# A change to a kernel

A Trainium2 kernel in Tile. Each change is traced through the code before it is run; then its result is given, and at the end why.

## The inputs

From the reference program:

~~~python
D_MODEL = 1024
BATCH = 1
SEQ = 256
DEPTH = 1
HEAD_DIM = 64
BRANCH_HEADS = 6
BRANCH_WIDTH = BRANCH_HEADS * HEAD_DIM
N_BRANCH = 5
MOBA_BLOCK = 256
MOBA_TOPK = 3
MOBA_QCHUNK = 64
DILATED_GROUPS = ((128, 1), (512, 4), (2048, 16))
N_DIL_GROUPS = 3
BAND = 128
FOX_BLOCK = 128
GDN_CHUNK = 64
CONV_K = 4
MEM_LEN = 256
MEM_HEADS = 4
MEM_HEAD_DIM = BRANCH_WIDTH // MEM_HEADS
A_QKV = 3 * BRANCH_WIDTH
B_QK = 2 * N_DIL_GROUPS * BRANCH_WIDTH
B_V = BRANCH_WIDTH
C_QKV = 3 * BRANCH_WIDTH
C_F = BRANCH_HEADS
D_QKV = 3 * BRANCH_WIDTH
D_BETA = BRANCH_HEADS
D_DECAY = BRANCH_HEADS
E_Q = BRANCH_WIDTH
Z_W = N_BRANCH * BRANCH_WIDTH
MERGE_W = N_BRANCH * D_MODEL
IN_SPLIT_SIZES = (A_QKV, B_QK, B_V, C_QKV, C_F, D_QKV, D_BETA, D_DECAY, E_Q, Z_W, MERGE_W)
D_IN = A_QKV + B_QK + B_V + C_QKV + C_F + D_QKV + D_BETA + D_DECAY + E_Q + Z_W + MERGE_W
DEEPNORM_ALPHA = (2 * DEPTH) ** 0.25
DEEPNORM_BETA = (8 * DEPTH) ** -0.25
NEG = -1e30
LN_EPS = 1e-5
RMS_EPS = 1e-6
def setup_inputs(seed: int = 0) -> dict:
    key = jax.random.key(seed)
    ks = jax.random.split(key, 16)
    nrm = jax.random.normal
    x = nrm(ks[0], (BATCH, SEQ, D_MODEL), jnp.float32)
    mem = nrm(ks[1], (BATCH, MEM_LEN, D_MODEL), jnp.float32)
    mem_ln_g = 1.0 + 0.02 * nrm(ks[2], (D_MODEL,), jnp.float32)
    mem_ln_b = 0.02 * nrm(ks[3], (D_MODEL,), jnp.float32)
    w_in = nrm(ks[4], (DEPTH, D_MODEL, D_IN), jnp.float32) * D_MODEL ** -0.5
    b_in = 0.02 * nrm(ks[5], (DEPTH, D_IN), jnp.float32)
    conv_w = nrm(ks[6], (DEPTH, CONV_K, D_QKV), jnp.float32) * CONV_K ** -0.5
    a_log = jnp.log(jax.random.uniform(ks[7], (DEPTH, BRANCH_HEADS), jnp.float32, 1.0, 16.0))
    dt = jnp.exp(jax.random.uniform(ks[8], (DEPTH, BRANCH_HEADS), jnp.float32, np.log(1e-3), np.log(1e-1)))
    dt_bias = dt + jnp.log(-jnp.expm1(-dt))
    gdn_norm_w = 1.0 + 0.02 * nrm(ks[9], (DEPTH, HEAD_DIM), jnp.float32)
    w_mem_kv = nrm(ks[10], (DEPTH, D_MODEL, 2 * BRANCH_WIDTH), jnp.float32) * D_MODEL ** -0.5
    w_branch = nrm(ks[11], (DEPTH, N_BRANCH, BRANCH_WIDTH, D_MODEL), jnp.float32) * (BRANCH_WIDTH ** -0.5 * DEEPNORM_BETA)
    w_out = nrm(ks[12], (DEPTH, D_MODEL, D_MODEL), jnp.float32) * (D_MODEL ** -0.5 * DEEPNORM_BETA)
    ln_g = 1.0 + 0.02 * nrm(ks[13], (DEPTH, D_MODEL), jnp.float32)
    ln_b = 0.02 * nrm(ks[14], (DEPTH, D_MODEL), jnp.float32)
    return {'x': x, 'mem': mem, 'mem_ln_g': mem_ln_g, 'mem_ln_b': mem_ln_b, 'w_in': w_in, 'b_in': b_in, 'conv_w': conv_w, 'a_log': a_log, 'dt_bias': dt_bias, 'gdn_norm_w': gdn_norm_w, 'w_mem_kv': w_mem_kv, 'w_branch': w_branch, 'w_out': w_out, 'ln_g': ln_g, 'ln_b': ln_b}
def setup_inputs(seed=0):
    import zlib
    import numpy as np
    out = dict(_drawn_inputs(seed))
    spreads = {}
    factors = {'mem': 5.7,
     'mem_ln_g': 8.0,
     'mem_ln_b': 24.464,
     'b_in': 8.0,
     'a_log': 2.93,
     'gdn_norm_w': 64.0,
     'w_mem_kv': 5.579,
     'ln_g': 7.523,
     'ln_b': 7.871}
    for name, (base, spread) in spreads.items():
        noise = np.random.default_rng([zlib.crc32(name.encode()), seed]).standard_normal(out[name].shape)
        drawn = base * np.exp(spread * noise) if base else spread * noise
        out[name] = jnp.asarray(drawn.astype(out[name].dtype))
    for name, factor in factors.items():
        out[name] = (out[name] * factor).astype(out[name].dtype)
    return out
~~~

## The kernel

This version passes the check below. Parts that the changes do not touch are left out, as marked.

~~~python
from contextlib import ExitStack
import numpy as np
import concourse.bass as bass
import concourse.tile as tile
from concourse import mybir
from concourse._compat import with_exitstack
F32 = mybir.dt.float32
F32R = mybir.dt.float32r
AF = mybir.ActivationFunctionType
ALU = mybir.AluOpType
AX = mybir.AxisListType
P = 128
S = 256
D = 1024
KD = 8
BW = 384
H = 6
HD = 64
NB = 5
BIG = 1.0e30
ALPHA = 2.0 ** 0.25
LN_EPS = 1e-5
RMS_EPS = 1e-6
MAGIC = 1.5 * 2.0 ** 17
QSCALE = {"cq": -0.125, "aq": -0.125, "bq0": -0.125, "bq1": -0.125, "bq2": -0.125, "eq": 96.0 ** -0.5}
ORDER = ("dk dq cq dv ck zc av za ak zd aq bq0 bk0 bk2 bq1 merge_a bk1 bv"
         " merge_c zb bq2 ze eq mk mv merge_d merge_b merge_e").split()
MERGES = [n for n in ORDER if n.startswith("merge")]
STREAMS = "base c levels solve b a gate_d cross norm".split()
LIVES = 2, 2, 1, 2
SIDE, GAP, LD, SA, NRAW, NHI = 3, 1, 4, 1, 7, 3
CW, WARM, NPR, FINE, LATE = 6, 7, 7, 1, 4
FM = (["dq", "dk", "dv", "zc", "cq", "ck", "za", "aq", "ak", "zb"]
      + ["bq0", "bk0", "bq1", "bk1", "bq2", "bk2", "ze", "eq", "mk", "zd"])
TM = ["av", "bv", "mv"]
BR = {"a": 0, "b": 1, "c": 2, "d": 3, "e": 4}
C_ID, C_TRI, C_ONE, C_LO, C_MA, C_MG1, C_MG2, C_MG3 = (
    0, 128, 256, 384, 385, 769, 1153, 1537)
C_N = 1921
def _consts():
    i = np.arange(P)
    c = np.zeros((P, C_N), np.float32)
    c[:, C_ID:C_ID + P] = np.eye(P)
    c[:, C_TRI:C_TRI + P] = i[:, None] <= i[None, :]
    c[:, C_ONE:C_ONE + P] = 1.0
    def mask(ok):
        m = np.where(ok, 0.0, BIG)
        return np.concatenate([m[:P, :P], m[P:, :]], axis=1)
# ... lines 49 to 57 left out
def kernel_body(ctx: ExitStack, tc: tile.TileContext, T: dict, out: bass.AP):
    nc = tc.nc
    cpool = ctx.enter_context(tc.tile_pool(name="cpool", bufs=1))
    wpool = ctx.enter_context(tc.tile_pool(name="wpool", bufs=3))
    f3 = ctx.enter_context(tc.tile_pool(name="f3", bufs=16))
    big = ctx.enter_context(tc.tile_pool(name="big", bufs=2))
    sp = ctx.enter_context(tc.tile_pool(name="sp", bufs=4))
    ps = ctx.enter_context(tc.tile_pool(name="ps", bufs=2, space=bass.MemoryType.PSUM))
    dr = ctx.enter_context(tc.tile_pool(name="dr", bufs=1, space=bass.MemoryType.DRAM))
    V_, A_, PE, G_ = nc.vector, nc.scalar, nc.tensor, nc.gpsimd
    keep = tc.keep_in_program_order
    uid = [0]
    def nm(s):
        uid[0] += 1
        return f"{s}_{uid[0]}"
    def bigt(shape, dt=F32):
        return big.tile(shape, dt, tag="big", name=nm("big"))
    def f3t(dt=F32, shape=(P, 3, S)):
        return f3.tile(list(shape), dt, tag="f3", name=nm("f3"))
    def spt(tag, shape, dt=F32, bufs=None):
        return sp.tile(list(shape), dt, tag=tag, name=nm(tag), bufs=bufs)
    def ct(name, shape, dt=F32):
        return cpool.tile(list(shape), dt, name=name)
    def pst(tag, shape, bufs):
        return ps.tile(list(shape), F32, tag=tag, name=nm(tag), bufs=bufs)
    def mmps(shape=(P, S)):
        return pst("mm", shape, 3)
    def lgps():
        return pst("lg", (P, 2, 512), 2)
    def avps(shape):
        return pst("av", shape, 1)
    def split(hi, lo, src):
        A_.activation(hi, src, AF.Copy)
        V_.tensor_tensor(lo, src, hi.bitcast(F32), op=ALU.subtract)
    def mm3(pt, lh, ll, rh, rl, first, last, pin=False):
        for l, r, start, stop in ((lh, rh, first, False), (lh, rl, False, False), (ll, rh, False, last)):
            ins = PE.matmul(pt, l, r, start=start, stop=stop)
            if pin:
                tc.keep_in_program_order(ins)
    def together(*products):
        for pt, l, r, start, stop in products:
            PE.matmul(pt, l, r, start=start, stop=stop)
    HR = (slice(0, 64), slice(64, 128))
    xhi, xlo = ct("xhi", (P, KD, S), F32R), ct("xlo", (P, KD, S), F32R)
    cst = ct("cst", (P, C_N))
# ... lines 103 to 106 left out
    yacc = ct("yacc", (P, KD, S))
    sc, fg, ngt, beta = ct("sc", (P, 2, 18)), ct("fg", (P, 2, 18)), ct("ngt", (P, 2, 18)), ct("beta", (P, 2, 6))
    R = {}
    def K(o, n=P):
        return cst[:, o:o + n]
    ident = K(C_ID)
    def b_col(name, m):
        i = FM.index(name) * 3 + m
        return bcol[:, i:i + 1]
    units = []
    class Unit:
        def __init__(self, src, n, chunks, after=None, before=None, parts=1):
            self.src, self.n, self.chunks, self.after, self.before = src, n, chunks, after, before
            self.parts = [slice(i * n // parts, (i + 1) * n // parts) for i in range(parts)]
        def load(self):
            self.r = wpool.tile([P, 1024], F32, tag="raw", name=nm("raw"), bufs=NRAW)
            for i, p in enumerate(self.parts):
                if self.before is not None:
                    self.before[0](i, len(self.parts))
                nc.sync.dma_start(self.r[:, p], self.src[:, p])
        def split(self):
            self.h = wpool.tile([P, 1024], F32R, tag="hi", name=nm("hi"), bufs=NHI)
            self.l = wpool.tile([P, 1024], F32R, tag="lo", name=nm("lo"), bufs=NHI)
            for i, p in enumerate(self.parts):
                if self.before is not None:
                    self.before[1](i, len(self.parts))
                split(self.h[:, p], self.l[:, p], self.r[:, p])
    def need(name):
        while name is not None and name not in done:
            assert side
            tick[0] += 1
            stepper(side, SIDE)
    def fm_unit(src, evac, a=None):
        st = {}
        def chunk(u, k0, k1):
            if k0 == 0:
                need(a)
                st["p"] = mmps()
            ahi, alo = (xhi, xlo) if a is None else (R["mhi"], R["mlo"])
            h, l = (t[:, :u.n].rearrange("p (k c) -> p k c", k=KD) for t in (u.h, u.l))
            for k in range(k0, k1):
                mm3(st["p"], h[:, k], l[:, k], ahi[:, k], alo[:, k], k == 0, k == KD - 1)
        units.append(Unit(src, 1024, [lambda u: chunk(u, 0, 3), lambda u: chunk(u, 3, 6), lambda u: chunk(u, 6, 8)],
                          lambda: evac(st["p"])))
    def fm_block(name, evac, a=None):
        w = T["wf"][FM.index(name)]
        for m in range(3):
            fm_unit(w[:, m * 1024:(m + 1) * 1024], lambda p, m=m: evac(p, m, b_col(name, m)), a)
    def tm_block(w, n, evac, a=None, before=None):
# ... lines 156 to 165 left out
        def after():
            for t in range(2):
                evac(st["p"][t], t)
        for i in range(4):
            units.append(Unit(w[:, i * 2 * n:(i + 1) * 2 * n], 2 * n,
                              [lambda u, i=i: chunk(u, i, 0), lambda u, i=i: chunk(u, i, 1)],
                              after if i == 3 else None,
                              None if before is None else [lambda j, n, i=i, f=f: f(i, j, n) for f in before],
                              2 if before is not None and i < FINE else 1))
    done = set()
    held = [0]
    side = []
    def flag(name):
        done.add(name)
    tick, ready = [0], {}
    def stepper(gens, n, force=False):
        k = 0
        for g in list(gens):
            if k == n:
                break
            if not force and ready.get(id(g), 0) > tick[0]:
                continue
            try:
                d = next(g)
                if d is not False:
                    k += 1
                    ready[id(g)] = tick[0] + (GAP if d is None else d)
            except StopIteration:
                gens.remove(g)
    def wait(*names):
        while not all(n in done for n in names):
            yield False
    xraw = {}
    def load_x(i, j, n):
        if i % 2 == 0 and j == 0:
            xraw["t"] = wpool.tile([P, 4, S], F32, tag="raw", name=nm("raw"), bufs=NRAW)
        w = 2 // n
        o = 2 * i + w * j
        xraw[i, j] = xraw["t"][:, o % 4:o % 4 + w]
        nc.sync.dma_start(xraw[i, j], T["xT"][:, o:o + w])
    def split_x(i, j, n):
        w = 2 // n
        o = 2 * i + w * j
        split(xhi[:, o:o + w], xlo[:, o:o + w], xraw[i, j])
# ... lines 210 to 219 left out
    def consts():
# ... lines 221 to 227 left out
        flag("consts")
    zero = ct("zero", (P, 512), mybir.dt.bfloat16)
    V_.memset(zero, 0.0)
    wup = lgps()
    for _ in range(WARM):
        PE.matmul(wup[:, 0], zero[:, 0:P], zero, start=True, stop=True)
    def scalars():
        yield from wait("sc")
        nc.sync.dma_start(cst[:, C_MA:], T["cst"][:, C_MA:])
        nc.sync.dma_start(gnw, T["gnw"])
        nc.sync.dma_start(mgb, T["mgb"])
        nc.sync.dma_start(vb, T["vb"].to_broadcast([P, 2, BW]))
        V_.tensor_scalar(cwh, cw, 0.5, None, op0=ALU.mult)
        hb = bcol[:, 3 * len(FM):]
        V_.tensor_scalar(hb, hb, 0.5, None, op0=ALU.mult)
        for n, f in [("z" + i, 0.5) for i in BR] + list(QSCALE.items()):
            i = FM.index(n) * 3
            V_.tensor_scalar(bcol[:, i:i + 3], bcol[:, i:i + 3], f, None, op0=ALU.mult)
        flag("bias")
        yield
        a, lp = ct("a", (P, 2, 12)), ct("lp", (P, 2, 12))
        e, s1, s2, ea = ct("e", (P, 24)), ct("s1", (P, 24)), ct("s2", (P, 24)), ct("ea", (P, 6))
        for t in range(2):
            V_.tensor_scalar(a[:, t, 0:6], sc[:, t, 0:6], -1.0, None, op0=ALU.mult)
            V_.tensor_tensor(a[:, t, 6:12], sc[:, t, 6:12], adt[:, 6:12], op=ALU.add)
        af, lpf = a.rearrange("p t c -> p (t c)"), lp.rearrange("p t c -> p (t c)")
        V_.scalar_tensor_tensor(e, af, -1.0, af, op0=ALU.mult, op1=ALU.max)
        A_.activation(beta, sc[:, :, 12:18], AF.Exp, scale=-1.0)
        A_.activation(ea, adt[:, 0:6], AF.Exp)
        yield
        A_.activation(e, e, AF.Exp, scale=-1.0)
        V_.tensor_scalar(beta, beta, 1.0, None, op0=ALU.add)
        V_.reciprocal(beta, beta)
        V_.tensor_scalar(ea, ea, -1.0, None, op0=ALU.mult)
        yield
        V_.tensor_scalar(s1, e, 2.0, None, op0=ALU.add)
        V_.reciprocal(s1, s1)
        V_.tensor_tensor(s1, s1, e, op=ALU.mult)
        V_.tensor_tensor(s2, s1, s1, op=ALU.mult)
        V_.tensor_scalar(lpf, s2, 2.0 / 17, None, op0=ALU.mult)
        for n in (15, 13, 11, 9, 7, 5, 3):
            V_.scalar_tensor_tensor(lpf, lpf, 2.0 / n, s2, op0=ALU.add, op1=ALU.mult)
        V_.scalar_tensor_tensor(lpf, lpf, 2.0, s1, op0=ALU.add, op1=ALU.mult)
        V_.scalar_tensor_tensor(lpf, af, 0.0, lpf, op0=ALU.max, op1=ALU.add)
        yield
        for t in range(2):
            V_.tensor_scalar(fg[:, t, 0:6], lp[:, t, 0:6], -1.0, None, op0=ALU.mult)
            V_.tensor_tensor(lp[:, t, 6:12], lp[:, t, 6:12], ea, op=ALU.mult)
            V_.tensor_scalar(fg[:, t, 6:12], lp[:, t, 6:12], MAGIC, -MAGIC, op0=ALU.add, op1=ALU.add)
            V_.tensor_tensor(fg[:, t, 12:18], lp[:, t, 6:12], fg[:, t, 6:12], op=ALU.subtract)
        yield
        lg = lgps()
        pt, p2 = lg[:, 0, :36].rearrange("p (t c) -> p t c", t=2), lg[0:18, 1, :S]
        PE.matmul(pt[:, 0], K(C_TRI), fg[:, 0], start=True, stop=True)
        PE.matmul(pt[:, 1], K(C_ONE), fg[:, 0], start=True, stop=False)
        PE.matmul(pt[:, 1], K(C_TRI), fg[:, 1], start=False, stop=True)
        PE.matmul(p2, fg[:, 0], K(C_TRI, 256), start=True, stop=False)
        PE.matmul(p2[:, P:], fg[:, 1], K(C_TRI), start=False, stop=True)
        yield
        V_.tensor_scalar(ngt, pt, -1.0, None, op0=ALU.mult)
        grow = ct("grow", (18, S))
        V_.tensor_copy(grow, p2)
        R["gscr"] = dr.tile([18, S], F32, name="gscr")
        yield
        nc.sync.dma_start(R["gscr"], grow)
        flag("scalars")
    dconv = {}
    def d_block(key, name):
        ci = FM.index(name) * 3
        def conv(xp, m):
            yield from wait("bias")
            w = cwh[:, ci + m]
            y = spt("yc", (P, S), bufs=2)
# ... lines 301 to 322 left out
    def conv_stream():
        while ("v", 2) not in done:
            if convs:
                busy[0] = 1
                yield from convs.pop(0)
                busy[0] = 0
            yield False
    def d_front():
        ssd, sqd = ct("ssd", (P, 2, 2, 6)), ct("sqd", (P, 2, 2, 6))
        rq, cj = ct("rq", (P, 2, 6)), ct("cj", (P, 2, 6))
        R["rq"] = rq
        for qi, key in ((1, "k"), (0, "q")):
            yield from wait((key, 2))
            lg = lgps()[:, :, :BW]
            for t in range(2):
                for m in range(3):
                    PE.transpose(lg[:, t, m * P:(m + 1) * P], dconv[key][:, m, t * P:(t + 1) * P], ident)
            yield
            for t in range(2):
                sq = spt("pr", (P, BW), bufs=NPR)
                A_.activation(sq, lg[:, t], AF.Square)
                yield
                V_.tensor_reduce(ssd[:, qi, t], sq.rearrange("p (h d) -> p h d", h=6), axis=AX.X, op=ALU.add)
        V_.tensor_scalar(ssd, ssd, RMS_EPS, None, op0=ALU.add)
        yield from wait("scalars", ("v", 2))
        A_.activation(sqd, ssd, AF.Sqrt)
        V_.reciprocal(cj, ssd[:, 1])
        V_.tensor_tensor(cj, cj, beta, op=ALU.mult)
        yield
        V_.reciprocal(rq, sqd[:, 0])
        V_.tensor_scalar(rq, rq, 0.125, None, op0=ALU.mult)
        W = R["V"] = f3t(shape=(P, 2, 6, HD))
        lg = lgps()[:, :, :BW]
        for t in range(2):
            for m in range(3):
                PE.transpose(lg[:, t, m * P:(m + 1) * P], dconv["v"][:, m, t * P:(t + 1) * P], ident)
        yield
        V_.tensor_tensor(W, lg.rearrange("p t (h d) -> p t h d", h=6), sqd[:, 1, :, :, None].to_broadcast([P, 2, 6, HD]), op=ALU.mult)
        AT, PT = bigt([P, 18, P]), bigt([P, 18, P])
        R["AT"], R["PT"] = AT, PT
        Gs = {}
        def rows(m):
            for h in (2 * m, 2 * m + 1):
                Gs[h] = G = spt("gr", (P, 2, S), bufs=2)
                for x in range(2):
                    r0 = 6 + 6 * x + h
                    nc.sync.dma_start(G[:, x], R["gscr"][r0:r0 + 1].to_broadcast([P, S]))
# ... lines 370 to 373 left out
        def pair(m):
            hs = (2 * m, 2 * m + 1)
            Es = []
            for h in hs:
                E = spt("pr", (P, 3, P), bufs=NPR)
                G = Gs.pop(h)
                V_.scalar_tensor_tensor(E[:, 0:2], G[:, 0], ngt[:, 0, 6 + h:7 + h], G[:, 1], op0=ALU.add, op1=ALU.add)
                V_.scalar_tensor_tensor(E[:, 2], G[:, 0, P:], ngt[:, 1, 6 + h:7 + h], G[:, 1, P:], op0=ALU.add, op1=ALU.add)
                G_.affine_select(E[:, 0::2], E[:, 0::2], pattern=[[0, 2], [1, P]], compare_op=ALU.is_ge,
                                 fill=-BIG, base=0, channel_multiplier=-1)
                Es.append(E)
                yield
            if m < 2:
                rows(m + 1)
            k, q = dconv["k"][:, m], dconv["q"][:, m]
            lgs = [lgps()[:, :, :384].rearrange("p x (b c) -> p x b c", b=3) for _ in range(2)]
            for lg, rhs in zip(lgs, (k, q)):
                together(*[(lg[:, x, 0:2], k[HR[x], 0:P], rhs[HR[x]], True, True) for x in range(2)],
                         *[(lg[:, x, 2], k[HR[x], P:], rhs[HR[x], P:], True, True) for x in range(2)])
            yield
            for x, h in enumerate(hs):
                E = Es[x]
                A_.activation(E[:, 0:2], E[:, 0:2], AF.Exp, bias=ngt[:, 0, 12 + h:13 + h])
                A_.activation(E[:, 2], E[:, 2], AF.Exp, bias=ngt[:, 1, 12 + h:13 + h])
            yield
            for lg, dst in zip(lgs, (AT, PT)):
                for x, h in enumerate(hs):
                    pt, E = lg[:, x], Es[x]
                    V_.scalar_tensor_tensor(dst[:, h:h + 13:12], pt[:, 0:2], cj[:, 0, h:h + 1], E[:, 0:2], op0=ALU.mult, op1=ALU.mult)
                    V_.scalar_tensor_tensor(dst[:, 6 + h], pt[:, 2], cj[:, 1, h:h + 1], E[:, 2], op0=ALU.mult, op1=ALU.mult)
                    yield
# ... lines 405 to 407 left out
    def d_base():
        yield from wait("AT")
        AT = R["AT"]
        ascr = dr.tile([8, 12, 16, 16], F32, name="ascr")
# ... lines 412 to 437 left out
        for src in (t16, u16):
            scr = dr.tile([8, 12, 16, 16], F32, name=nm("scr"))
            nc.sync.dma_start(scr.rearrange("b g j c -> (b g) j c"), src)
            scrs.append(scr)
        for _ in range(3):
            yield
        for b in range(8):
            r = slice(16 * b, 16 * b + 16)
            for scr, dst, n in zip(scrs, (Tc, Uc), (2, 4)):
                c = slice(16 * (b % n), 16 * (b % n) + 16)
                nc.sync.dma_start(dst[r, :, c], scr[b].rearrange("g j c -> j g c"))
# ... lines 449 to 451 left out
        flag("base")
    def d_levels():
        yield from wait("base")
        AT, Tc, Uc = R["AT"], R["Tc"], R["Uc"]
        br = [(slice(32 * b, 32 * b + 32), 32 * (b % 2)) for b in range(4)]
        y = lgps()[:, 0, :192].rearrange("p (g c) -> p g c", g=12)
        for g in range(12):
            for r, c in br:
                keep(PE.matmul(y[r, g], AT[r, g, r], Tc[r, g, 0:16], start=True, stop=True))
        yield
        ys = spt("Y", (P, 12, 32), bufs=1)
        A_.activation(ys[:, :, 0:16], y, AF.Copy)
        yield 2
        lg = lgps()
        z, zt = [lg[:, i, :192].rearrange("p (g c) -> p g c", g=12) for i in range(2)]
        for g in range(12):
            for r, c in br:
                keep(PE.matmul(z[r.start:r.start + 16, g], ys[r, g, 0:16], Uc[r, g, c + 16:c + 32], start=True, stop=True))
        for g in range(12):
            for r, c in br[0::2]:
                keep(PE.matmul(zt[r, g], Uc[r, g, 0:32], ys[r, g, 0:16], start=True, stop=True))
        yield
        for r, c in br[0::2]:
            V_.scalar_tensor_tensor(Tc[r, :, 0:16], zt[r], K(C_LO, 1)[r], Tc[r, :, 0:16], op0=ALU.mult, op1=ALU.add)
        for r, c in br:
            V_.tensor_scalar(Uc[r.start:r.start + 16, :, c + 16:c + 32], z[r.start:r.start + 16], -1.0, None, op0=ALU.mult)
        yield 2
        ab = [(slice(64 * b, 64 * b + 32), slice(64 * b + 32, 64 * b + 64)) for b in range(2)]
        y = lgps()[:, 0, :384].rearrange("p (g c) -> p g c", g=12)
        for g in range(12):
            for i, j in ab:
                keep(PE.matmul(y[j, g], AT[i, g, j], Tc[i, g], start=True, stop=True))
        yield
        ys = spt("Y", (P, 12, 32), bufs=1)
        for i, j in ab:
            A_.activation(ys[j], y[j], AF.Copy)
        yield 2
        z = lgps()[:, 0, :384].rearrange("p (g c) -> p g c", g=12)
        for g in range(12):
            for i, j in ab:
                keep(PE.matmul(z[i, g], ys[j, g], Uc[j, g, 32:64], start=True, stop=True))
        yield
        for i, j in ab:
            V_.tensor_scalar(Uc[i, :, 32:64], z[i], -1.0, None, op0=ALU.mult)
        yield
        flag("levels")
    def d_solve():
        yield from wait("levels")
        AT, PT, Uc, V = R["AT"], R["PT"], R["Uc"], R["V"]
        W = f3t(shape=(P, 2, 6, HD))
        for t in range(2):
            if t == 1:
                pt = lgps()[:, 0, :BW].rearrange("p (h d) -> p h d", h=6)
                for h in range(H):
                    keep(PE.matmul(pt[:, h], AT[:, 12 + h], W[:, 0, h], start=True, stop=True))
                yield
                V_.tensor_tensor(V[:, 1], V[:, 1], pt, op=ALU.subtract)
                yield
            for b in range(2):
                r = slice(64 * b, 64 * b + 64)
                if b == 1:
                    pt = lgps()[:, 0, :BW].rearrange("p (h d) -> p h d", h=6)
                    for h in range(H):
                        keep(PE.matmul(pt[r, h], AT[0:64, 6 * t + h, r], W[0:64, t, h], start=True, stop=True))
                    yield
                    V_.tensor_tensor(V[r, t], V[r, t], pt[r], op=ALU.subtract)
                    yield
                pt = lgps()[:, 0, :BW].rearrange("p (h d) -> p h d", h=6)
                for h in range(H):
                    keep(PE.matmul(pt[r, h], Uc[r, 6 * t + h], V[r, t, h], start=True, stop=True))
                yield
                V_.tensor_copy(W[r, t], pt[r])
                yield
        od = R["od"] = f3t(shape=(P, 2, 6, HD))
        rq = R["rq"]
        lg = lgps()[:, :, :384].rearrange("p t (h d) -> p t h d", h=6)
        for t in range(2):
            pt = lg[:, t]
            for h in range(H):
                if t == 0:
                    PE.matmul(pt[:, h], PT[:, h], W[:, 0, h], start=True, stop=True)
                else:
                    PE.matmul(pt[:, h], PT[:, 12 + h], W[:, 0, h], start=True, stop=False)
                    PE.matmul(pt[:, h], PT[:, 6 + h], W[:, 1, h], start=False, stop=True)
                if h % 2:
                    yield
            V_.tensor_tensor(od[:, t], pt, rq[:, t, :, None].to_broadcast([P, 6, HD]), op=ALU.mult)
            yield
            sq = spt("pr", (P, 6, HD), bufs=NPR)
            A_.activation(sq, od[:, t], AF.Square)
            yield
            ss = spt("ss", (P, 6), bufs=2)
            V_.tensor_reduce(ss, sq, axis=AX.X, op=ALU.add)
            V_.tensor_scalar(ss, ss, 1.0 / HD, RMS_EPS, op0=ALU.mult, op1=ALU.add)
            yield
            A_.activation(ss, ss, AF.Sqrt)
            yield
            V_.reciprocal(ss, ss)
            V_.tensor_tensor(od[:, t], od[:, t], ss[:, :, None].to_broadcast([P, 6, HD]), op=ALU.mult)
        flag("od")
# ... lines 552 to 564 left out
    def gate(oT, zs, m, dst, scalar=None):
        g = spt("og", (P, S), bufs=2)
        if scalar is None:
            V_.tensor_tensor(g, oT, zs[:, m], op=ALU.mult)
        else:
            V_.scalar_tensor_tensor(g, oT, scalar, zs[:, m], op0=ALU.mult, op1=ALU.mult)
        yield
        split(dst[0][:, m], dst[1][:, m], g)
    def proj_qk(name, scale):
        def evac(p, m, b):
            if m == 0:
                R[name] = f3t()
            A_.activation(R[name][:, m], p, AF.Identity, bias=b, scale=1.0 if scale is None else scale)
            if m == 2:
                flag(name)
        fm_block(name, evac)
    def proj_v(name, i):
        def evac(p, t):
            if t == 0:
                R[name] = f3t(shape=(P, 2, BW))
            V_.tensor_tensor(R[name][:, t], p, vb[:, i], op=ALU.add)
            if t == 1:
                flag(name)
        tm_block(T["wt"][TM.index(name)], BW, evac)
    SL = ((0, slice(0, P)), (1, slice(P, 384)))
    def attend(br, groups, vname, maskf, width):
        yield from wait("z" + br, vname)
        v, zs = R[vname], R["z" + br]
        dst = R["og" + br] = (f3t(F32R), f3t(F32R))
        ng = len(groups)
        def pair(m):
            mx, sm_ = [[spt(n, (P, 2, ng), bufs=6) for _ in range(2)] for n in ("mx", "sm")]
            L = [[], []]
            for g, (qn, kn) in enumerate(groups):
                yield from wait(qn, kn)
                q, k = R[qn][:, m], R[kn][:, m]
                mk = yield from maskf(m, g)
                lg = lgps()
                pts = [lg[:, x, :384] for x in range(2)]
                together(*[(pts[x][:, 0:P], q[HR[x], 0:P], k[HR[x], 0:P], True, True) for x in range(2)],
                         *[(pts[x][:, P:], q[HR[x], P:], k[HR[x]], True, True) for x in range(2)])
                for x in range(2):
                    l = spt("pr", (P, 384), bufs=NPR)
                    for t, sl in SL:
                        V_.tensor_tensor_reduce(l[:, sl], pts[x][:, sl], mk[x][:, sl], 1.0, 3.0e38, ALU.add, ALU.min, mx[x][:, t, g:g + 1])
                    L[x].append(l)
                yield
            mms = []
            for x in range(2):
                if ng > 1:
                    mm_ = spt("mm", (P, 2), bufs=4)
                    V_.tensor_reduce(mm_, mx[x], axis=AX.X, op=ALU.min)
                else:
                    mm_ = mx[x][:, :, 0]
                mms.append(mm_)
            yield
            for g in range(ng):
                for x in range(2):
                    l = L[x][g]
                    for t, sl in SL:
                        A_.activation(l[:, sl], l[:, sl], AF.Exp, bias=mms[x][:, t:t + 1], scale=-1.0, accum_out=sm_[x][:, t, g:g + 1])
                    yield
                    if g:
                        V_.tensor_tensor(L[x][0], L[x][0], l, op=ALU.add)
            for x in range(2):
                rs = spt("rs", (P, 2), bufs=4)
                if ng > 1:
                    V_.tensor_reduce(rs, sm_[x], axis=AX.X, op=ALU.add)
                    V_.reciprocal(rs, rs)
                else:
                    V_.reciprocal(rs, sm_[x][:, :, 0])
                l = L[x][0]
                for t, sl in SL:
                    V_.tensor_scalar(l[:, sl], l[:, sl], rs[:, t:t + 1], None, op0=ALU.mult)
            yield
            lg = lgps()[:, :, :384]
            for x in range(2):
                for i in range(3):
                    PE.transpose(lg[:, x, i * P:(i + 1) * P], L[x][0][:, i * P:(i + 1) * P], ident)
            yield
            pT = spt("pT", (P, 2, 3, P), bufs=2)
            A_.activation(pT.rearrange("p x i c -> p x (i c)"), lg, AF.Copy)
            yield
            av = avps((P, S))
            vs = [slice((2 * m + x) * HD, (2 * m + x + 1) * HD) for x in range(2)]
            together(*[(av[HR[x]], v[:, 0, vs[x]], pT[:, x, 0:2], True, False) for x in range(2)],
                     *[(av[HR[x], P:], v[:, 1, vs[x]], pT[:, x, 2], False, True) for x in range(2)])
            yield
            yield from gate(av, zs, m, dst)
        todo = [pair(m) for m in range(3)]
        live = []
        while todo or live:
            while todo and len(live) < width:
                live.append(todo.pop(0))
            stepper(live, width)
            yield 1
        flag("og" + br)
# ... lines 662 to 672 left out
    def mask_s(o):
        def f(m, g):
            return [K(o[g], 384)] * 2
            yield
        return f
    st, mv, rstd = ct("st", (P, 2, 2, 6)), ct("mv", (P, 2, 2)), ct("rstd", (P, 2))
    def mem_norm():
        yield from wait("bk2", "od")
        held[0] = 2
        yield
# ... lines 683 to 685 left out
        mr = [wpool.tile([P, 1024], F32, tag="raw", name=nm("raw"), bufs=NRAW) for _ in range(2)]
# ... lines 687 to 690 left out
        for t in range(2):
            for c in range(2):
                V_.bn_stats(st[:, t, c], mr[t][:, c * 512:(c + 1) * 512])
                yield
            V_.bn_aggr(mv[:, t], st[:, t].rearrange("p c s -> p (c s)"))
# ... lines 696 to 699 left out
        V_.reciprocal(rstd, rstd)
        for t in range(2):
            V_.tensor_scalar(mr[t], mr[t], mv[:, t, 0:1], rstd[:, t:t + 1], op0=ALU.subtract, op1=ALU.mult)
        yield
        mhi, mlo = R["mhi"], R["mlo"] = bigt([P, KD, S], F32R), bigt([P, KD, S], F32R)
        for k0 in (0, 4):
            lg = lgps().rearrange("p b (k c) -> p (b k) c", k=2)
            for k in range(k0, k0 + 4):
                for t in range(2):
                    PE.transpose(lg[:, k - k0, t * P:(t + 1) * P], mr[t][:, k * P:(k + 1) * P], ident)
            yield
            for k in range(k0, k0 + 4):
                g = spt("og", (P, S), bufs=2)
                V_.tensor_scalar(g, lg[:, k - k0], mgb[:, 0, k:k + 1], mgb[:, 1, k:k + 1], op0=ALU.mult, op1=ALU.add)
                split(mhi[:, k], mlo[:, k], g)
                yield
        held[0] = 0
# ... lines 717 to 726 left out
    def evac_ve(p, t):
        if t == 0:
            R["ve"] = f3t(shape=(P, 2, BW))
        A_.activation(R["ve"][:, t], p, AF.Copy)
        if t == 1:
            flag("ve")
    def token_gate(o, zs, br, scalar=None):
        dst = R["og" + br] = (f3t(F32R), f3t(F32R))
        lg = lgps().rearrange("p b (m c) -> p (b m) c", m=2)
        for m in range(3):
            for t in range(2):
                PE.transpose(lg[:, m, t * P:(t + 1) * P], o[:, t, m * P:(m + 1) * P], ident)
        yield
        for m in range(3):
            yield from gate(lg[:, m], zs, m, dst, scalar)
        flag("og" + br)
    HQ = [[(0, 0, 96)], [(0, 96, 128), (1, 0, 64)], [(1, 64, 128), (2, 0, 32)], [(2, 0, 128)]]
    def cross():
        yield from wait("ze", "eq", "ve")
        ke, kp, qe, ve = R["ke"], R["kp"], R["eq"], R["ve"]
        oe = f3t(shape=(P, 2, BW))
        avt, smt = {}, {}
        def pair(t, g):
            if g == 0:
                smt[t] = spt("sme", (P, 4), bufs=2)
            lg = lgps()
            hs = (2 * g, 2 * g + 1)
            for x, h in enumerate(hs):
                parts = HQ[h]
                for i, (m, a0, a1) in enumerate(parts):
                    krhs = kp if (h == 3) else ke[:, m]
                    PE.matmul(lg[:, x, :S], qe[a0:a1, m, t * P:(t + 1) * P], krhs[a0:a1], start=i == 0, stop=i == len(parts) - 1)
            yield
            mxe = spt("mxe", (P, 2), bufs=3)
            V_.tensor_reduce(mxe, lg[:, :, :S], axis=AX.X, op=ALU.max, negate=True)
            yield
            pes = []
            for x, h in enumerate(hs):
                pe = spt("pr", (P, S), bufs=NPR)
                A_.activation(pe, lg[:, x, :S], AF.Exp, bias=mxe[:, x:x + 1], accum_out=smt[t][:, h:h + 1])
                pes.append(pe)
            yield
            p2 = lgps()[:, 0].rearrange("p (i x c) -> p i x c", i=2, x=2)
            for pe, pt in zip(pes, (p2[:, 0], p2[:, 1])):
                for x in range(2):
                    PE.transpose(pt[:, x], pe[:, x * P:(x + 1) * P], ident)
            yield
            pT = spt("pT", (P, 2, 2, P), bufs=2)
            A_.activation(pT, p2, AF.Copy)
            yield
            if g == 0:
                avt[t] = avps((P, 4, 96))
            for i, h in enumerate(hs):
                for x in range(2):
                    PE.matmul(avt[t][:, h], pT[:, i, x], ve[:, x, h * 96:(h + 1) * 96], start=x == 0, stop=x == 1)
            if g == 1:
                yield
                rse = spt("rse", (P, 4), bufs=2)
                V_.reciprocal(rse, smt[t])
                V_.tensor_tensor(oe[:, t].rearrange("p (h d) -> p h d", h=4), avt[t],
                                 rse[:, :, None].to_broadcast([P, 4, 96]), op=ALU.mult)
        todo = [pair(t, g) for t in range(2) for g in range(2)]
        live = []
        while todo or live:
            while todo and len(live) < LIVES[3]:
                live.append(todo.pop(0))
            stepper(live, LIVES[3])
            yield 1
        yield from token_gate(oe, R["ze"], "e")
    def d_gate():
        yield from wait("od", "zd")
        yield from token_gate(R["od"].rearrange("p t h d -> p t (h d)"), R["zd"], "d", gnw)
    yhl = []
# ... lines 800 to 805 left out
            def evac(p, d=d, st_=st_):
                th = st_["th"] = spt("th", (P, S), bufs=3)
                i = 3 * len(FM) + 8 * n + d
                A_.activation(th, p, AF.Tanh, bias=bcol[:, i:i + 1], scale=0.5)
            fm_unit(T["wm"][n][:, d * 1024:(d + 1) * 1024], evac)
            def chunk(u, st_=st_):
                need("og" + br)
                gh, gl = R["og" + br]
                p = st_["p"] = mmps()
                h, l = (t[:, :u.n].rearrange("p (k c) -> p k c", k=3) for t in (u.h, u.l))
                for k in range(3):
                    mm3(p, h[:, k], l[:, k], gh[:, k], gl[:, k], k == 0, k == 2)
# ... lines 818 to 832 left out
        def split(self):
            self.h, self.l = [f3t(F32R, (P, 512)) for _ in range(2)], [f3t(F32R, (P, 512)) for _ in range(2)]
            for c in range(2):
                split(self.h[c], self.l[c], self.r[:, c * 512:(c + 1) * 512])
    def late_units():
        for k in (6, 7):
            units.append(Late(T["wo"][:, k * 1024:(k + 1) * 1024], 1024, []))
            late.append((units[-1], k))
    def out_units():
        PC = [((0, 512), (512, 1024)), ((0, 512), (512, 768), (768, 1024))]
# ... lines 843 to 889 left out
    def load_res():
        yield from wait("ogd", "ve")
        xres = R["xres"] = bigt([P, 2, D])
        nc.sync.dma_start(xres, T["x"].rearrange("(t p) d -> p t d", p=P))
# ... lines 894 to 905 left out
        elif n in ("av", "bv"):
# ... lines 907 to 957 left out
    def cols(name):
        if name == "mk":
            return kv[:, 0:384]
        if name == "mv":
            return kv[:, 384:768]
        return w[:, start[name]:start[name] + 384]
    def fm(m):
        n = m.shape[1] // P
        return m.reshape(KD, P, n, P).transpose(1, 2, 0, 3).reshape(P, n * 1024)
# ... lines 967 to 989 left out
def kernel(**inputs):
# ... lines 991 to 994 left out
    for name, a in _layout(inputs).items():
        arrays[f"in_{name}_dram"] = a
        T[name] = nc.dram_tensor(f"in_{name}_dram", a.shape, mybir.dt.from_np(a.dtype), kind="ExternalInput").ap()
    out = nc.dram_tensor("out_0_dram", (S, D), F32, kind="ExternalOutput").ap()
# ... lines 999 to 1003 left out
~~~

## The check

Each version is built for the chip and then run in the instruction-level simulator with its race detector on. The run must end, and the outputs must be finite and agree with the reference within bounds. A version can fail by a data race, a semaphore race, a deadlock, NaN or inf, wrong values, a read of memory that it has not written, or a refusal by the build. The simulator fills memory that was never written with NaN and refuses most reads of bytes that still belong to an earlier tile. Tile gives a tile its slot at its first write; tiles of one tag take their slots in the order in which the code first writes them, while other ready work may be reordered; a deadlock over slots is found when the kernel is built.

## Change 1, to the kernel above

~~~diff
--- before.py
+++ after.py
@@ -29,6 +29,7 @@
 STREAMS = "base c levels solve b a gate_d cross norm".split()
 LIVES = 2, 2, 1, 2
 SIDE, GAP, LD, SA, NRAW, NHI = 3, 1, 4, 1, 7, 3
+EVERY, BURST = 6, "burst"
 CW, WARM, NPR, FINE, LATE = 6, 7, 7, 1, 4
 FM = (["dq", "dk", "dv", "zc", "cq", "ck", "za", "aq", "ak", "zb"]
       + ["bq0", "bk0", "bq1", "bk1", "bq2", "bk2", "ze", "eq", "mk", "zd"])
@@ -96,7 +97,7 @@
                 tc.keep_in_program_order(ins)
     def together(*products):
         for pt, l, r, start, stop in products:
-            PE.matmul(pt, l, r, start=start, stop=stop)
+            keep(PE.matmul(pt, l, r, start=start, stop=stop))
     HR = (slice(0, 64), slice(64, 128))
     xhi, xlo = ct("xhi", (P, KD, S), F32R), ct("xlo", (P, KD, S), F32R)
     cst = ct("cst", (P, C_N))
@@ -178,16 +179,21 @@
     def flag(name):
         done.add(name)
     tick, ready = [0], {}
-    def stepper(gens, n, force=False):
+    def stepper(gens, n):
         k = 0
+        if tick[0] % EVERY == 0:
+            n = len(gens)
         for g in list(gens):
             if k == n:
                 break
-            if not force and ready.get(id(g), 0) > tick[0]:
+            if ready.get(id(g), 0) > tick[0]:
                 continue
             try:
                 d = next(g)
-                if d is not False:
+                if d == BURST:
+                    k += 1
+                    ready[id(g)] = -(-(tick[0] + GAP) // EVERY) * EVERY
+                elif d is not False:
                     k += 1
                     ready[id(g)] = tick[0] + (GAP if d is None else d)
             except StopIteration:
@@ -230,7 +236,7 @@
     V_.memset(zero, 0.0)
     wup = lgps()
     for _ in range(WARM):
-        PE.matmul(wup[:, 0], zero[:, 0:P], zero, start=True, stop=True)
+        keep(PE.matmul(wup[:, 0], zero[:, 0:P], zero, start=True, stop=True))
     def scalars():
         yield from wait("sc")
         nc.sync.dma_start(cst[:, C_MA:], T["cst"][:, C_MA:])
@@ -275,14 +281,14 @@
             V_.tensor_tensor(lp[:, t, 6:12], lp[:, t, 6:12], ea, op=ALU.mult)
             V_.tensor_scalar(fg[:, t, 6:12], lp[:, t, 6:12], MAGIC, -MAGIC, op0=ALU.add, op1=ALU.add)
             V_.tensor_tensor(fg[:, t, 12:18], lp[:, t, 6:12], fg[:, t, 6:12], op=ALU.subtract)
-        yield
+        yield BURST
         lg = lgps()
         pt, p2 = lg[:, 0, :36].rearrange("p (t c) -> p t c", t=2), lg[0:18, 1, :S]
-        PE.matmul(pt[:, 0], K(C_TRI), fg[:, 0], start=True, stop=True)
-        PE.matmul(pt[:, 1], K(C_ONE), fg[:, 0], start=True, stop=False)
-        PE.matmul(pt[:, 1], K(C_TRI), fg[:, 1], start=False, stop=True)
-        PE.matmul(p2, fg[:, 0], K(C_TRI, 256), start=True, stop=False)
-        PE.matmul(p2[:, P:], fg[:, 1], K(C_TRI), start=False, stop=True)
+        keep(PE.matmul(pt[:, 0], K(C_TRI), fg[:, 0], start=True, stop=True))
+        keep(PE.matmul(pt[:, 1], K(C_ONE), fg[:, 0], start=True, stop=False))
+        keep(PE.matmul(pt[:, 1], K(C_TRI), fg[:, 1], start=False, stop=True))
+        keep(PE.matmul(p2, fg[:, 0], K(C_TRI, 256), start=True, stop=False))
+        keep(PE.matmul(p2[:, P:], fg[:, 1], K(C_TRI), start=False, stop=True))
         yield
         V_.tensor_scalar(ngt, pt, -1.0, None, op0=ALU.mult)
         grow = ct("grow", (18, S))
@@ -333,10 +339,11 @@
         R["rq"] = rq
         for qi, key in ((1, "k"), (0, "q")):
             yield from wait((key, 2))
+            yield BURST
             lg = lgps()[:, :, :BW]
             for t in range(2):
                 for m in range(3):
-                    PE.transpose(lg[:, t, m * P:(m + 1) * P], dconv[key][:, m, t * P:(t + 1) * P], ident)
+                    keep(PE.transpose(lg[:, t, m * P:(m + 1) * P], dconv[key][:, m, t * P:(t + 1) * P], ident))
             yield
             for t in range(2):
                 sq = spt("pr", (P, BW), bufs=NPR)
@@ -348,14 +355,14 @@
         A_.activation(sqd, ssd, AF.Sqrt)
         V_.reciprocal(cj, ssd[:, 1])
         V_.tensor_tensor(cj, cj, beta, op=ALU.mult)
-        yield
+        yield BURST
         V_.reciprocal(rq, sqd[:, 0])
         V_.tensor_scalar(rq, rq, 0.125, None, op0=ALU.mult)
         W = R["V"] = f3t(shape=(P, 2, 6, HD))
         lg = lgps()[:, :, :BW]
         for t in range(2):
             for m in range(3):
-                PE.transpose(lg[:, t, m * P:(m + 1) * P], dconv["v"][:, m, t * P:(t + 1) * P], ident)
+                keep(PE.transpose(lg[:, t, m * P:(m + 1) * P], dconv["v"][:, m, t * P:(t + 1) * P], ident))
         yield
         V_.tensor_tensor(W, lg.rearrange("p t (h d) -> p t h d", h=6), sqd[:, 1, :, :, None].to_broadcast([P, 2, 6, HD]), op=ALU.mult)
         AT, PT = bigt([P, 18, P]), bigt([P, 18, P])
@@ -382,7 +389,7 @@
                 G_.affine_select(E[:, 0::2], E[:, 0::2], pattern=[[0, 2], [1, P]], compare_op=ALU.is_ge,
                                  fill=-BIG, base=0, channel_multiplier=-1)
                 Es.append(E)
-                yield
+                yield BURST
             if m < 2:
                 rows(m + 1)
             k, q = dconv["k"][:, m], dconv["q"][:, m]
@@ -452,6 +459,7 @@
         flag("base")
     def d_levels():
         yield from wait("base")
+        yield BURST
         AT, Tc, Uc = R["AT"], R["Tc"], R["Uc"]
         br = [(slice(32 * b, 32 * b + 32), 32 * (b % 2)) for b in range(4)]
         y = lgps()[:, 0, :192].rearrange("p (g c) -> p g c", g=12)
@@ -461,7 +469,7 @@
         yield
         ys = spt("Y", (P, 12, 32), bufs=1)
         A_.activation(ys[:, :, 0:16], y, AF.Copy)
-        yield 2
+        yield BURST
         lg = lgps()
         z, zt = [lg[:, i, :192].rearrange("p (g c) -> p g c", g=12) for i in range(2)]
         for g in range(12):
@@ -475,7 +483,7 @@
             V_.scalar_tensor_tensor(Tc[r, :, 0:16], zt[r], K(C_LO, 1)[r], Tc[r, :, 0:16], op0=ALU.mult, op1=ALU.add)
         for r, c in br:
             V_.tensor_scalar(Uc[r.start:r.start + 16, :, c + 16:c + 32], z[r.start:r.start + 16], -1.0, None, op0=ALU.mult)
-        yield 2
+        yield BURST
         ab = [(slice(64 * b, 64 * b + 32), slice(64 * b + 32, 64 * b + 64)) for b in range(2)]
         y = lgps()[:, 0, :384].rearrange("p (g c) -> p g c", g=12)
         for g in range(12):
@@ -485,7 +493,7 @@
         ys = spt("Y", (P, 12, 32), bufs=1)
         for i, j in ab:
             A_.activation(ys[j], y[j], AF.Copy)
-        yield 2
+        yield BURST
         z = lgps()[:, 0, :384].rearrange("p (g c) -> p g c", g=12)
         for g in range(12):
             for i, j in ab:
@@ -497,6 +505,7 @@
         flag("levels")
     def d_solve():
         yield from wait("levels")
+        yield BURST
         AT, PT, Uc, V = R["AT"], R["PT"], R["Uc"], R["V"]
         W = f3t(shape=(P, 2, 6, HD))
         for t in range(2):
@@ -506,7 +515,7 @@
                     keep(PE.matmul(pt[:, h], AT[:, 12 + h], W[:, 0, h], start=True, stop=True))
                 yield
                 V_.tensor_tensor(V[:, 1], V[:, 1], pt, op=ALU.subtract)
-                yield
+                yield BURST
             for b in range(2):
                 r = slice(64 * b, 64 * b + 64)
                 if b == 1:
@@ -515,26 +524,27 @@
                         keep(PE.matmul(pt[r, h], AT[0:64, 6 * t + h, r], W[0:64, t, h], start=True, stop=True))
                     yield
                     V_.tensor_tensor(V[r, t], V[r, t], pt[r], op=ALU.subtract)
-                    yield
+                    yield BURST
                 pt = lgps()[:, 0, :BW].rearrange("p (h d) -> p h d", h=6)
                 for h in range(H):
                     keep(PE.matmul(pt[r, h], Uc[r, 6 * t + h], V[r, t, h], start=True, stop=True))
                 yield
                 V_.tensor_copy(W[r, t], pt[r])
-                yield
+                yield BURST
         od = R["od"] = f3t(shape=(P, 2, 6, HD))
         rq = R["rq"]
         lg = lgps()[:, :, :384].rearrange("p t (h d) -> p t h d", h=6)
         for t in range(2):
             pt = lg[:, t]
+            if t:
+                yield BURST
             for h in range(H):
                 if t == 0:
-                    PE.matmul(pt[:, h], PT[:, h], W[:, 0, h], start=True, stop=True)
+                    keep(PE.matmul(pt[:, h], PT[:, h], W[:, 0, h], start=True, stop=True))
                 else:
-                    PE.matmul(pt[:, h], PT[:, 12 + h], W[:, 0, h], start=True, stop=False)
-                    PE.matmul(pt[:, h], PT[:, 6 + h], W[:, 1, h], start=False, stop=True)
-                if h % 2:
-                    yield
+                    keep(PE.matmul(pt[:, h], PT[:, 12 + h], W[:, 0, h], start=True, stop=False))
+                    keep(PE.matmul(pt[:, h], PT[:, 6 + h], W[:, 1, h], start=False, stop=True))
+            yield
             V_.tensor_tensor(od[:, t], pt, rq[:, t, :, None].to_broadcast([P, 6, HD]), op=ALU.mult)
             yield
             sq = spt("pr", (P, 6, HD), bufs=NPR)
@@ -595,19 +605,27 @@
         def pair(m):
             mx, sm_ = [[spt(n, (P, 2, ng), bufs=6) for _ in range(2)] for n in ("mx", "sm")]
             L = [[], []]
-            for g, (qn, kn) in enumerate(groups):
-                yield from wait(qn, kn)
-                q, k = R[qn][:, m], R[kn][:, m]
-                mk = yield from maskf(m, g)
-                lg = lgps()
-                pts = [lg[:, x, :384] for x in range(2)]
-                together(*[(pts[x][:, 0:P], q[HR[x], 0:P], k[HR[x], 0:P], True, True) for x in range(2)],
-                         *[(pts[x][:, P:], q[HR[x], P:], k[HR[x]], True, True) for x in range(2)])
-                for x in range(2):
-                    l = spt("pr", (P, 384), bufs=NPR)
-                    for t, sl in SL:
-                        V_.tensor_tensor_reduce(l[:, sl], pts[x][:, sl], mk[x][:, sl], 1.0, 3.0e38, ALU.add, ALU.min, mx[x][:, t, g:g + 1])
-                    L[x].append(l)
+            for gs in [(0, 1), (2,)] if ng > 1 else [(0,)]:
+                ops = []
+                for g in gs:
+                    qn, kn = groups[g]
+                    yield from wait(qn, kn)
+                    mk = yield from maskf(m, g)
+                    ops.append((g, R[qn][:, m], R[kn][:, m], mk))
+                yield BURST
+                pg = []
+                for g, q, k, mk in ops:
+                    lg = lgps()
+                    pts = [lg[:, x, :384] for x in range(2)]
+                    together(*[(pts[x][:, 0:P], q[HR[x], 0:P], k[HR[x], 0:P], True, True) for x in range(2)],
+                             *[(pts[x][:, P:], q[HR[x], P:], k[HR[x]], True, True) for x in range(2)])
+                    pg.append(pts)
+                for (g, q, k, mk), pts in zip(ops, pg):
+                    for x in range(2):
+                        l = spt("pr", (P, 384), bufs=NPR)
+                        for t, sl in SL:
+                            V_.tensor_tensor_reduce(l[:, sl], pts[x][:, sl], mk[x][:, sl], 1.0, 3.0e38, ALU.add, ALU.min, mx[x][:, t, g:g + 1])
+                        L[x].append(l)
                 yield
             mms = []
             for x in range(2):
@@ -636,15 +654,15 @@
                 l = L[x][0]
                 for t, sl in SL:
                     V_.tensor_scalar(l[:, sl], l[:, sl], rs[:, t:t + 1], None, op0=ALU.mult)
-            yield
+            yield BURST
             lg = lgps()[:, :, :384]
             for x in range(2):
                 for i in range(3):
-                    PE.transpose(lg[:, x, i * P:(i + 1) * P], L[x][0][:, i * P:(i + 1) * P], ident)
+                    keep(PE.transpose(lg[:, x, i * P:(i + 1) * P], L[x][0][:, i * P:(i + 1) * P], ident))
             yield
             pT = spt("pT", (P, 2, 3, P), bufs=2)
             A_.activation(pT.rearrange("p x i c -> p x (i c)"), lg, AF.Copy)
-            yield
+            yield BURST
             av = avps((P, S))
             vs = [slice((2 * m + x) * HD, (2 * m + x + 1) * HD) for x in range(2)]
             together(*[(av[HR[x]], v[:, 0, vs[x]], pT[:, x, 0:2], True, False) for x in range(2)],
@@ -700,13 +718,15 @@
         V_.reciprocal(rstd, rstd)
         for t in range(2):
             V_.tensor_scalar(mr[t], mr[t], mv[:, t, 0:1], rstd[:, t:t + 1], op0=ALU.subtract, op1=ALU.mult)
-        yield
+        yield BURST
         mhi, mlo = R["mhi"], R["mlo"] = bigt([P, KD, S], F32R), bigt([P, KD, S], F32R)
         for k0 in (0, 4):
             lg = lgps().rearrange("p b (k c) -> p (b k) c", k=2)
+            if k0:
+                yield BURST
             for k in range(k0, k0 + 4):
                 for t in range(2):
-                    PE.transpose(lg[:, k - k0, t * P:(t + 1) * P], mr[t][:, k * P:(k + 1) * P], ident)
+                    keep(PE.transpose(lg[:, k - k0, t * P:(t + 1) * P], mr[t][:, k * P:(k + 1) * P], ident))
             yield
             for k in range(k0, k0 + 4):
                 g = spt("og", (P, S), bufs=2)
@@ -732,30 +752,32 @@
             flag("ve")
     def token_gate(o, zs, br, scalar=None):
         dst = R["og" + br] = (f3t(F32R), f3t(F32R))
+        yield BURST
         lg = lgps().rearrange("p b (m c) -> p (b m) c", m=2)
         for m in range(3):
             for t in range(2):
-                PE.transpose(lg[:, m, t * P:(t + 1) * P], o[:, t, m * P:(m + 1) * P], ident)
+                keep(PE.transpose(lg[:, m, t * P:(t + 1) * P], o[:, t, m * P:(m + 1) * P], ident))
         yield
         for m in range(3):
             yield from gate(lg[:, m], zs, m, dst, scalar)
         flag("og" + br)
     HQ = [[(0, 0, 96)], [(0, 96, 128), (1, 0, 64)], [(1, 64, 128), (2, 0, 32)], [(2, 0, 128)]]
     def cross():
-        yield from wait("ze", "eq", "ve")
+        yield from wait("ze", "eq", "ve", "ogb")
         ke, kp, qe, ve = R["ke"], R["kp"], R["eq"], R["ve"]
         oe = f3t(shape=(P, 2, BW))
         avt, smt = {}, {}
         def pair(t, g):
             if g == 0:
                 smt[t] = spt("sme", (P, 4), bufs=2)
+            yield BURST
             lg = lgps()
             hs = (2 * g, 2 * g + 1)
             for x, h in enumerate(hs):
                 parts = HQ[h]
                 for i, (m, a0, a1) in enumerate(parts):
                     krhs = kp if (h == 3) else ke[:, m]
-                    PE.matmul(lg[:, x, :S], qe[a0:a1, m, t * P:(t + 1) * P], krhs[a0:a1], start=i == 0, stop=i == len(parts) - 1)
+                    keep(PE.matmul(lg[:, x, :S], qe[a0:a1, m, t * P:(t + 1) * P], krhs[a0:a1], start=i == 0, stop=i == len(parts) - 1))
             yield
             mxe = spt("mxe", (P, 2), bufs=3)
             V_.tensor_reduce(mxe, lg[:, :, :S], axis=AX.X, op=ALU.max, negate=True)
@@ -765,20 +787,20 @@
                 pe = spt("pr", (P, S), bufs=NPR)
                 A_.activation(pe, lg[:, x, :S], AF.Exp, bias=mxe[:, x:x + 1], accum_out=smt[t][:, h:h + 1])
                 pes.append(pe)
-            yield
+            yield BURST
             p2 = lgps()[:, 0].rearrange("p (i x c) -> p i x c", i=2, x=2)
             for pe, pt in zip(pes, (p2[:, 0], p2[:, 1])):
                 for x in range(2):
-                    PE.transpose(pt[:, x], pe[:, x * P:(x + 1) * P], ident)
+                    keep(PE.transpose(pt[:, x], pe[:, x * P:(x + 1) * P], ident))
             yield
             pT = spt("pT", (P, 2, 2, P), bufs=2)
             A_.activation(pT, p2, AF.Copy)
-            yield
+            yield BURST
             if g == 0:
                 avt[t] = avps((P, 4, 96))
             for i, h in enumerate(hs):
                 for x in range(2):
-                    PE.matmul(avt[t][:, h], pT[:, i, x], ve[:, x, h * 96:(h + 1) * 96], start=x == 0, stop=x == 1)
+                    keep(PE.matmul(avt[t][:, h], pT[:, i, x], ve[:, x, h * 96:(h + 1) * 96], start=x == 0, stop=x == 1))
             if g == 1:
                 yield
                 rse = spt("rse", (P, 4), bufs=2)
~~~

### Trace

1. Hunks in order.
- `EVERY, BURST = 6, "burst"`: new constants.
- `together`: matmuls wrapped in `keep`; callers write "lg" and "av" PSUM.
- `stepper`: `force` removed; at ticks divisible by 6 all generators step; BURST defers a generator to the next multiple of 6.
- Warm-up: `keep` on `wup` ("lg").
- `scalars`, `d_front`, `d_levels`, `d_solve`: `keep` on PE instructions, BURST before each `lgps()` group; the od loop loses `if h % 2: yield`.
- `attend.pair`: groups (0,1) take two "lg" tiles in one step, reductions follow; tags "lg" (2 slots), "pr" (7), "av" (1).
- `mem_norm`: `lgps()` called, then `if k0: yield BURST`, then transposes.
- `token_gate`: BURST before transposes.
- `cross`: waits for "ogb"; BURST before logits, transposes, "av" matmuls; tags "sme", "mxe", "pr", "pT", "av".

2. `stepper` arithmetic. `-(-(tick+1)//6)*6`: tick 0 gives 6, tick 5 gives 6, tick 6 gives 12, tick 11 gives 12. `d == BURST` with None, False, 1 or 2 is False, so the old branch is kept. `n = len(gens)` rebinds a local. Both printed inner callers pass two arguments; the main loop is left out. An inner `stepper(live, ...)` that advances nothing is followed by `yield 1`, and `need` does `tick[0] += 1`, so deferred generators get their tick.

3. `keep` on PE. Does the argument exist? `ins = PE.matmul(...)` shows matmul returns an instruction; `keep(PE.transpose(...))` is a new use whose return is not printed. What changes for slots: the weight matmuls in `mm3` stay free by default (`pin=False`), but every side-stream PE instruction is now fixed in code order within its burst. A pinned write that needs a slot closes a cycle when every slot of its tag is held and each holder's last reader depends on an instruction pinned behind that write. The steps below count such cases.

4. `attend`, ng = 3, step after the first BURST. "lg" tile A (g=0) and tile B (g=1) fill both slots; their readers, the eight `tensor_tensor_reduce`, are in the same step. "pr" holds 4 tiles, then 6 after g=2, of 7. L order is still g = 0, 1, 2, so `L[x][g]` indexes correctly. Row halves `HR[x]` write `lg[:, x]`, separate banks (512 fp32 each). If `d_solve`'s od tile holds a slot across both t, A takes the other and B waits for A's reductions, which need "pr" and "mx" slots; 4 "pr" slots are available unless other streams hold more than 3.

5. `cross` waiting for "ogb". ORDER puts merge_b after mv and before merge_e, and `need("ogb")` steps the side list, so "ogb" is set without `cross`. With b finished, its 6 "pr" tiles no longer compete; two live pairs use 4 "pr". `mem_norm` precedes "ve", so it is finished too.

6. `cross` live pairs by hand, `LIVES[3]` = 2. Call P00, P01, P10, P11 the pairs (t, g). Steps per pair: s0 BURST; s1 logits; s2 max; s3 exp BURST; s4 transposes; s5 pT copy BURST; s6 av matmuls; for g=1, s7 normalise. Let B be a burst tick.
- P00, P01: s0 before B; s1 at B; s2 about B+1; s3 about B+2; s4 at B+6; s5 B+7; s6 at B+12.
- At B+12 P00 writes `avt[0]` and returns in the same `next`: StopIteration, no count. P01 adds heads 2, 3 to `avt[0]` and yields.
- Next call: live = [P01, P10]. P01 s7 emits the reader of `avt[0]`; P10 s0. P10 ready B+18.
- Next call: P01 stops; P10 skipped. Next call: P11 joins, s0.
With `cross` stepped every tick this is B+15, so P11 is also ready at B+18 and the pairs align. With few side streams left (SIDE = 3) it is stepped nearly every tick. Alignment holds unless P11 joins after B+17.

7. Aligned case, "lg". At B: P00 tile 1, P01 tile 2. Readers: max at B+1, exp at B+2, emitted before s4 at B+6, which takes tiles 3 and 4. The exps need "pr" and "sme" only. `d_gate`'s `token_gate` may hold a third tile at a burst; its readers are `gate` DVE ops, whose "og" slots are freed by `split` into f3, not by later PE work, unless f3 slots are waiting on merges. Then tile 2 waits for tile 1's exps, which have no PE dependency. No cycle there.

8. "pT" (2 slots) and "av" (1 slot). P00 and P01 each take one "pT" at B+7, released by s6 at B+12; the next pairs write at B+25. `avt[1]` is first written at B+30, after `avt[0]`'s reader at B+13. In `cross` the av groups share one bank: each head has `start=x == 0` then stop, pinned consecutively, so no group is open when the next start clears bits.

9. `attend` with width 2 (LIVES[0], LIVES[1]), ng = 1. Pairs 0 and 1 both reach the av step at the same burst: `av = avps(...)` twice with one slot. Pair 1's matmuls wait for pair 0's `gate` read, a DVE op emitted a tick later that depends on pair 0's matmuls, an "og" slot and `zs`; no later PE instruction. The DVE may be reordered by Tile, so that wait resolves. Transposes take two "lg" tiles released by ACT copies into two "pT" slots.

10. Two attend streams together: c and a may overlap, both ahead of `cross` in STREAMS, and bursts align all four pairs. "pT" then has four tiles for two slots. Code order: transposes T1..T4 at B, copies at B+1, av matmuls at B+6. T3 needs an "lg" slot: freed by copy 1 (pT slot 1). T4: copy 2 (slot 2). Copies 3, 4 wait for av matmuls 1, 2, which follow T4 in code order; T4 has already run. That resolves with four tiles. A further "lg" user pinned ahead of those av matmuls in their own burst needs tile 3 or 4 released, which needs copy 3, which needs av matmul 1, pinned behind it: a cycle. With three pT writers pending, one "lg" slot stays blocked and the other circulates. ORDER has zc at 6th place, za/aq at 8th and 11th, so c probably leads a; the overlap depends on the left-out driver and `mask_c`.

11. `mem_norm`: `lgps()` before the BURST takes no slot until the first transpose writes; tiles of one tag are first written in the order of the writes, so nothing is held early. `d_solve` od: t=1 groups per head open and close consecutively in bank 1.

12. Weighing. No value, shape or operand changes; PSUM groups stay contiguous under `keep`. The only live danger is a slot cycle from pinned PE order plus burst alignment, possible in step 10 but not shown by printed lines, since it needs c and a in the same phase with four pairs. The riskiest new access is the double `lgps()` in `attend`, closed by the reductions in the same step, and the b/cross overlap is closed by `wait("ze", "eq", "ve", "ogb")`. The forecast is a narrow pass, with a build-time deadlock as the next most likely result.

Verdict before the run: it passes the check (chance of passing: 57 in 100).

### Result

The version passed the check.

## Why change 1 passed

A near version deadlocked:

~~~text
DeadlockException: Deadlock detected!
Tile pr_845_4940 (needed by I-4941, InstActivation from kernel.py::788) is waiting for a slot of tag 'pr' of pool 'sp' (bufs=7); all of that tag's slots are held by pr_829_4882, pr_830_4885, pr_831_4888, pr_832_4891, pr_842_4934, pr_843_4936, pr_844_4938.
Tile lg_859_5005 (needed by I-5006, InstMatmult from kernel.py::794) is waiting for a slot of tag 'lg' of pool 'ps' (bufs=2); all of that tag's slots are held by lg_834_4898, lg_856_4994.
Tile hi_911_5266 (needed by I-5268, InstActivation from kernel.py::91) is waiting for a slot of tag 'hi' of pool 'wpool' (bufs=3); all of that tag's slots are held by hi_872_5054, hi_896_5181, hi_906_5233.
[cut]
~~~

From that version to this one:

~~~diff
--- before.py
+++ after.py
@@ -764,5 +764,5 @@
     HQ = [[(0, 0, 96)], [(0, 96, 128), (1, 0, 64)], [(1, 64, 128), (2, 0, 32)], [(2, 0, 128)]]
     def cross():
-        yield from wait("ze", "eq", "ve")
+        yield from wait("ze", "eq", "ve", "ogb")
         ke, kp, qe, ve = R["ke"], R["kp"], R["eq"], R["ve"]
         oe = f3t(shape=(P, 2, BW))
~~~

The weak place is tag "pr" (`NPR` = 7 slots), shared by `attend` and `cross`. With ng = 3, one `attend.pair` keeps 2 × 3 = 6 "pr" tiles in `L`. The two live `cross` pairs each write two `pe` tiles, 4 more. 6 + 4 = 10 exceeds 7. `yield from wait("ze", "eq", "ve", "ogb")` keeps the two apart: `flag("og" + br)` follows the last pair of b, so `cross` writes no `pe` before all b tiles have their readers in code order.

The near version lacks "ogb". Its message shows activation I-4941 waiting for `pr_845_4940`, with seven holders: `pr_829_4882` to `pr_832_4891` (four, numbered 3 apart, which fits b's groups (0, 1) with two `tensor_tensor_reduce` per tile) and `pr_842_4934` to `pr_844_4938` (three, numbered 2 apart, which fits `pe` with one Exp per tile, the waiting tile being the fourth). `lg_859_5005`, needed by matmul I-5006, waits on `lg_834_4898` and `lg_856_4994`. By the numbers, `lg_834_4898` is likely the `cross` logits tile that the blocked Exp reads, and `lg_856_4994` likely b's group 2, whose reductions write "pr" tiles that come after `pr_845_4940` in code order. b's four tiles wait for those reductions, and the first `pe` tiles wait for the transposes into `lg_859_5005`.

The rule comes from the check and the message: a tile gets its slot at its first write, tiles of one tag in code order, and a slot cycle stops the build. The earlier kernel had the same three-name wait. It had only a plain `yield` between b's groups, where the change puts a `yield BURST` before group 2 and so leaves ticks for the `cross` Exps in between; that likely protected it (not run separately).

On a chip. No chip run of this version is shown, and a pass in the simulator leaves that open.

The trace in hindsight. The code shows a slip in step 6: P01 ends in the same `next` that emits its s7, so P11 joins at B+14, not B+15; the pairs still align at B+18. Step 5 decided it: it counted b's 6 "pr" tiles against the 4 of two live `cross` pairs and closed on the added "ogb"; the near version's deadlock confirms that line is needed. Step 12 named this closure but ranked the double `lgps()` as riskiest. The result settles two doubts: `keep(PE.transpose(...))` builds (step 3), and the c/a cycle over "pT" and "lg" (step 10) does not form in this schedule. Steps 2, 6 and 10 rested on the left-out main loop, and step 10 also on `mask_c`. Step 5's claim that `mem_norm` finishes before "ve" relies on `need(a)` and a flag in left-out lines.

To carry over. When a Tile change pins PE instructions in program order and aligns several generator streams to the same ticks, add up, per shared pool tag, the tiles each stream that can overlap holds at once, and compare the sum with `bufs`. Where it is larger, find the wait that keeps those streams apart, or show that no holder's last reader depends on a write that waits for a slot.
